# A change to a kernel

A Trainium2 kernel in Tile. Each change is traced through the code before it is run; then its result is given, and at the end why.

## The inputs

From the reference program:

~~~python
D_MODEL = 1024
BATCH = 1
SEQ = 512
DEPTH = 2
RMS_EPS = 1e-6
SSD_HEADS = 16
SSD_HEAD_DIM = 64
SSD_INNER = SSD_HEADS * SSD_HEAD_DIM
SSD_STATE = 128
SSD_GROUPS = 4
SSD_CONV = 4
SSD_CHUNK = 128
SSD_CONV_DIM = SSD_INNER + 2 * SSD_GROUPS * SSD_STATE
GLA_HEADS = 4
GLA_DK = 64
GLA_DV = 128
GLA_KEY = GLA_HEADS * GLA_DK
GLA_VAL = GLA_HEADS * GLA_DV
GLA_RANK = 16
GLA_TAU = 16.0
GLA_CHUNK = 16
ATT_PATTERNS = ((128, 1), (512, 4), (2048, 16))
ATT_GROUPS = 3
ATT_HEADS_PER_GROUP = 4
ATT_HEADS = ATT_GROUPS * ATT_HEADS_PER_GROUP
ATT_HEAD_DIM = 128
ATT_OUT = ATT_HEADS_PER_GROUP * ATT_HEAD_DIM
ATT_BLOCK = 128
ROPE_THETA = 10000.0
N_BRANCH = 3
BRANCH_WIDTHS = (SSD_INNER, GLA_VAL, ATT_OUT)
BRANCH_TOTAL = SSD_INNER + GLA_VAL + ATT_OUT
IN_WIDTHS = (SSD_INNER, SSD_CONV_DIM, SSD_HEADS, GLA_KEY, GLA_KEY, GLA_VAL, GLA_RANK, GLA_VAL,
             3 * ATT_HEADS * ATT_HEAD_DIM, N_BRANCH * D_MODEL)
IN_COLS = sum(IN_WIDTHS)
FFN_HIDDEN = 2816
FFN_CONV = 3
~~~

## The kernel

This version passes the check below.

~~~python
import math
from collections import deque
from contextlib import ExitStack
import numpy as np
import concourse.bass as bass
import concourse.tile as tile
from concourse import mybir
from concourse._compat import with_exitstack
F32 = mybir.dt.float32
F32R = mybir.dt.float32r
I32 = mybir.dt.int32
U8 = mybir.dt.uint8
AF = mybir.ActivationFunctionType
ALU = mybir.AluOpType
AX = mybir.AxisListType
PSUM = bass.MemoryType.PSUM
P = 128
T = 512
D = 1024
KD = D // P
EPS = 1e-6
NEG = -1.0e30
C_Z, C_XBC, C_DT, C_GQ, C_GK, C_GV, C_GLR, C_GR, C_QKV, C_GATE = (
    0, 1024, 3072, 3088, 3344, 3600, 4112, 4128, 4640, 9248)
FFN = 2816
KF = FFN // P
ATT_C = 1.0 / math.sqrt(128.0)
O_N1, O_N2, O_SCW, O_SCB, O_SNW, O_GB, O_GNW, O_FCW, O_FCB, N_PC = (
    0, 8, 16, 80, 96, 104, 106, 107, 173, 195)
def weight_plan(depth):
    plan = []
    for l in range(depth):
        def cm(name, blocks):
            assert len(blocks) == 8
            plan.append(("cm", name, l, tuple(blocks)))
        def tm(col0):
            for k in range(0, KD, 2):
                plan.append(("tm", "w_in", l, (k, col0)))
        def col(name, col0):
            cm(name, [(k, col0) for k in range(KD)])
        for g in range(3):
            tm(C_QKV + 3072 + 512 * g)
        for h in range(4):
            for g in range(3):
                for s in range(2):
                    col("w_in", C_QKV + 1536 * s + (4 * g + h) * P)
        plan.append(("small", "w_in", l, None))
        for m in range(2):
            col("w_in", C_GQ + m * P)
            col("w_in", C_GK + m * P)
        tm(C_GV)
        tm(C_GR)
        for m in range(0, KD, 2):
            col("w_in", C_GATE + 2 * D + m * P)
            col("w_in", C_GATE + 2 * D + (m + 1) * P)
            cm("w_branch", [(12 + k, (m + j) * P) for j in range(2) for k in range(4)])
        for gp in range(2):
            tm(C_Z + 512 * gp)
            for g in (2 * gp, 2 * gp + 1):
                col("w_in", C_XBC + (8 + g) * P)
                col("w_in", C_XBC + (12 + g) * P)
                col("w_in", C_XBC + 2 * g * P)
                col("w_in", C_XBC + (2 * g + 1) * P)
            for m in range(4 * gp, 4 * gp + 4, 2):
                col("w_in", C_GATE + D + m * P)
                col("w_in", C_GATE + D + (m + 1) * P)
                cm("w_branch", [(8 + k, (m + j) * P) for j in range(2) for k in range(4)])
        for m in range(KD):
            col("w_in", C_GATE + m * P)
        for m in range(KD):
            col("w_branch", m * P)
        for m in range(KD):
            col("w_out", m * P)
        for j in range(KF):
            col("ffn_up", j * P)
            col("ffn_up", FFN + j * P)
        down = [(k, m * P) for m in range(KD) for k in range(KF)]
        for i in range(0, len(down), 8):
            cm("ffn_down", down[i:i + 8])
    return plan
def shape_constants():
    f = np.float32
    half = 64
    inv = (10000.0 ** (-np.arange(half, dtype=np.float64) / half)).astype(f)
    ang = (np.arange(T, dtype=f)[None, :] * inv[:, None]).astype(np.float64)
    cos, sin = np.cos(ang).astype(f), np.sin(ang).astype(f)
    rope = np.stack([np.concatenate([cos, cos]), np.concatenate([-sin, sin])], axis=1)
    i = np.arange(P)
    ident = np.eye(P, dtype=f)
    tri = (i[:, None] <= i[None, :]).astype(f)
    strict = (i[:, None] > i[None, :]).astype(f)
    mats = np.stack([ident, tri, strict], axis=1)
    m0 = np.full((P, 256), NEG, f)
    m0[:, :128][i[None, :] >= i[:, None]] = 0.0
    m0[:, 128:][i[None, :] <= i[:, None]] = 0.0
    m12 = np.full((P, 256), NEG, f)
    m12[:, :128][i[None, :] <= i[:, None]] = 0.0
    m12[:, 128:][(i[None, :] <= i[:, None]) & ((i[:, None] - i[None, :]) % 4 == 0)] = 0.0
    amask = np.stack([m0, m12], axis=1)
    to_res = (i[:, None] // 4 == i[None, :] % 32).astype(f)
    sel = np.stack([to_res, to_res.T], axis=1)
    is_r = (i[:, None] % 4 == np.arange(4)[None, :]).astype(f)
    is_b = (i[:, None] // 32 == np.arange(4)[None, :]).astype(f)
    own = np.stack([is_r, is_b], axis=1)
    own64 = np.concatenate([i[:, None] % 16 == np.arange(16)[None, :],
                            i[:, None] % 64 // 16 == np.arange(4)[None, :]], axis=1).astype(f)
    lev = np.zeros((P, 7, 64), f)
    for n in range(7):
        L = 1 << n
        c = np.arange(64)
        lev[:, n] = (i[:, None] // (2 * L) == c[None, :] // L) & (i[:, None] % (2 * L) < L)
    return {"rope": rope, "mats": mats, "amask": amask, "sel": sel, "own": own, "own64": own64, "lev": lev}
FORCED = []
BACC = {"dynamic_dma_scratch_size": 1024}
@with_exitstack
def hybrid_decoder(ctx: ExitStack, tc: tile.TileContext, ins, out):
    nc = tc.nc
    depth = ins["pc"].shape[0]
    plan = weight_plan(depth)
    pos = [0]
    ids = [0]
    def nm(s):
        ids[0] += 1
        return f"{s}_{ids[0]}"
    cp = ctx.enter_context(tc.tile_pool(name="cp", bufs=1))
    lp = ctx.enter_context(tc.tile_pool(name="lp", bufs=1))
    raw_p = ctx.enter_context(tc.tile_pool(name="raw", bufs=3))
    wgt_p = ctx.enter_context(tc.tile_pool(name="wgt", bufs=3))
    big_p = ctx.enter_context(tc.tile_pool(name="big", bufs=54))
    sml_p = ctx.enter_context(tc.tile_pool(name="sml", bufs=20))
    psum_p = ctx.enter_context(tc.tile_pool(name="psum", bufs=8, space=PSUM))
    def big(shape, dt=F32, n="b"):
        return big_p.tile(shape, dt, tag="b", name=nm(n))
    def sml(shape, dt=F32, n="s"):
        return sml_p.tile(shape, dt, tag="s", name=nm(n))
    def pp():
        return psum_p.tile([P, 512], F32, tag="ps", name=nm("pp"))
    def mx():
        return psum_p.tile([P, 512], F32, tag="ps", name=nm("mx"))
    V, A, PE = nc.vector, nc.scalar, nc.tensor
    large = deque()
    def flush():
        while large:
            o, l, r, start, stop = large.popleft()
            PE.matmul(o, lhsT=l, rhs=r, start=start, stop=stop)
    def follow():
        if large:
            o, l, r, start, stop = large.popleft()
            PE.matmul(o, lhsT=l, rhs=r, start=start, stop=stop)
    def mm(o, l, r, start, stop):
        PE.matmul(o, lhsT=l, rhs=r, start=start, stop=stop)
        follow()
    def transpose(o, i, idn):
        PE.transpose(o, i, idn)
        follow()
    def mm3(o, l, r, start, stop):
        large.append((o, l[0], r[0], start, False))
        large.append((o, l[0], r[1], False, False))
        large.append((o, l[1], r[0], False, stop))
    def f(ap):
        return ap.bitcast(F32)
    sides = []
    now = [0]
    def tick():
        now[0] = pos[0]
        for s in list(sides):
            if s[1] <= now[0]:
                step(s)
    def step(s):
        try:
            s[1] = now[0] + next(s[0])
        except StopIteration:
            sides.remove(s)
    def side(gen, lag):
        s = [gen, now[0] + lag]
        sides.append(s)
        return s
    def soon(fn):
        def once():
            fn()
            return
            yield
        side(once(), 1)
    def finish(s):
        while s in sides:
            FORCED.append((now[0], s[0].__name__))
            step(s)
    raws, units = [], []
    def fetch(n):
        while len(raws) < min(n, len(plan)):
            r = raw_p.tile([P, 1024], F32, tag="raw", name=nm("raw"))
            nc.sync.dma_start(out=r, in_=ins["wall"][len(raws)])
            raws.append(r)
    def parts(n):
        while len(units) < min(n, len(plan)):
            r = raws[len(units)]
            h = wgt_p.tile([P, 1024], F32R, tag="wh", name=nm("wh"))
            A.copy(h, r)
            lo = wgt_p.tile([P, 1024], F32R, tag="wl", name=nm("wl"))
            V.tensor_sub(lo, r, f(h))
            units.append((h, lo))
    def unit(kind):
        u = pos[0]
        assert plan[u][0] == kind, (plan[u], kind)
        pos[0] += 1
        fetch(u + 5)
        parts(u + 3)
        return units[u]
    def run():
        tick()
        flush()
    def proj_cm(o, rhs, kind="cm"):
        h, lo = unit(kind)
        for k in range(KD):
            s = slice(k * P, (k + 1) * P)
            mm3(o, (h[:, s], lo[:, s]), rhs[k], k == 0, k == KD - 1)
        run()
    def proj_tm(cols, pre=None):
        o = [pp() for _ in range(4)]
        for k in range(0, KD, 2):
            if pre and k == 0:
                pre()
            h, lo = unit("tm")
            for kk in range(2):
                s = slice(kk * 512, (kk + 1) * 512)
                for c in range(4):
                    l = (xh[k + kk][:, cols(c)], xl[k + kk][:, cols(c)])
                    mm3(o[c], l, (h[:, s], lo[:, s]), k + kk == 0, k + kk == KD - 1)
            run()
        return o
    def blk(c):
        return slice(c * P, (c + 1) * P)
    def res(r):
        return bass.ds(r, P, step=4)
    mats = cp.tile([P, 3, P], F32, name="mats")
    amask = cp.tile([P, 2, 256], F32, name="amask")
    sel = cp.tile([P, 2, P], F32, name="sel")
    own = cp.tile([P, 2, 4], F32, name="own")
    lev = cp.tile([P, 7, 256], U8, name="lev")
    xs = [cp.tile([P, T], F32, name=f"x{m}") for m in range(KD)]
    pcs, rows, gws = [], [], []
    for l in range(depth):
        pcs.append(cp.tile([P, N_PC], F32, name=f"pc{l}"))
        rows.append(cp.tile([P, 48], F32, name=f"rows{l}"))
        gws.append(cp.tile([16, 256], F32, name=f"gw{l}"))
    fnw = cp.tile([P, KD], F32, name="fnw")
    ident, tri, strict = mats[:, 0], mats[:, 1], mats[:, 2]
    ident_r = cp.tile([P, P], F32R, name="ident_r")
    own64 = cp.tile([P, 20], F32, name="own64")
    own_c = cp.tile([P, 4, P], F32R, name="own_c")
    later = cp.tile([P, T], F32R, name="later")
    ones = cp.tile([P, P], F32, name="ones")
    V.memset(ones, 1.0)
    def constants():
        for t, n in ((mats, "mats"), (own64, "own64"), (amask, "amask"), (sel, "sel"), (own, "own"), (fnw, "fnw")):
            nc.sync.dma_start(out=t, in_=ins[n])
        for l in range(depth):
            if l:
                nc.sync.dma_start(out=pcs[l], in_=ins["pc"][l])
            nc.sync.dma_start(out=rows[l], in_=ins["rows"][l].partition_broadcast(P))
            nc.sync.dma_start(out=gws[l], in_=ins["gw"][l])
        levf = big([P, 7, 64], n="levf")
        nc.sync.dma_start(out=levf, in_=ins["lev"])
        for n in range(7):
            V.tensor_copy(lev[:, n].rearrange("p (c i) -> p c i", c=4), levf[:, n:n + 1].to_broadcast([P, 4, 64]))
        V.tensor_copy(ident_r, ident)
        V.tensor_copy(own_c, own64[:, 16:20].unsqueeze(2).to_broadcast([P, 4, P]))
        V.tensor_scalar(later.rearrange("p (h t) -> p h t", h=4), strict.unsqueeze(1).to_broadcast([P, 4, P]), NEG, None, ALU.mult)
    xh = [cp.tile([P, T], F32R, name=f"xh{m}") for m in range(KD)]
    xl = [cp.tile([P, T], F32R, name=f"xl{m}") for m in range(KD)]
    xhl = list(zip(xh, xl))
    rstdB = cp.tile([P, T], F32, name="rstdB")
    rs = cp.tile([P, 8], F32, name="rs")
    hr = cp.tile([P, 4], F32, name="hr")
    def rsqrt(dst, t, n):
        i = sml([P, n], I32)
        V.tensor_scalar(i, t.bitcast(I32), 1, None, ALU.logical_shift_right)
        V.tensor_scalar(i, i, -1, 0x5F3759DF, ALU.mult, ALU.add)
        y = i.bitcast(F32)
        for it in range(3):
            a = sml([P, n])
            V.tensor_mul(a, y, y)
            V.scalar_tensor_tensor(a, a, -0.5, t, ALU.mult, ALU.mult)
            o = dst if it == 2 else sml([P, n])
            V.scalar_tensor_tensor(o, a, 1.5, y, ALU.add, ALU.mult)
            y = o
    def split(h, lo, src, w):
        A.activation(h, src, AF.Copy, scale=w)
        V.scalar_tensor_tensor(lo, src, w, f(h), ALU.mult, ALU.subtract)
    def square(m, acc):
        if m == 0:
            A.activation(acc, xs[m], AF.Square)
        else:
            sq = big([P, T], n="sq")
            A.activation(sq, xs[m], AF.Square)
            V.tensor_add(acc, acc, sq)
    def norm_split(m, w):
        split(xh[m], xl[m], xs[m], w[:, m:m + 1])
    def norm_stats(acc, both):
        n = 8 if both else 4
        ss = mx()
        for c in range(n):
            mm(ss[:, c:c + 1], acc[:, blk(c) if c < 4 else res(c - 4)], ones[:, 0:1], True, True)
        return factors(ss, n)
    def factors(ss, n):
        t = sml([P, n])
        V.tensor_scalar(t, ss[:, :n], 1.0 / D, EPS, ALU.mult, ALU.add)
        rsqrt(rs[:, :n], t, n)
        if n == 8:
            V.tensor_scalar(hr, rs[:, :4], 0.5, None, ALU.mult)
        dg = big([P, T], n="dg")
        for c in range(4):
            V.tensor_scalar(dg[:, blk(c)], ident, rs[:, c:c + 1], None, ALU.mult)
        return dg
    def norm_side(acc, both):
        dg = norm_stats(acc, both)
        yield 1
        b = mx()
        mm(b, ones, dg, True, True)
        A.copy(rstdB, b)
    def attention(yh, yl, pre):
        vt = []
        for g in range(3):
            o = proj_tm(blk, pre) if g == 0 else proj_tm(res)
            tl = []
            for c in range(4):
                v = big([P, T], n="v")
                j = c if g == 0 else 4 + c
                A.activation(v, o[c], AF.Copy, scale=rs[:, j:j + 1])
                tl.append(v)
            vt.append(tl)
        cosR, sinR = big([P, T], n="cosR"), big([P, T], n="sinR")
        for i, t in enumerate((cosR, sinR)):
            nc.sync.dma_start(out=t, in_=ins["rope"][:, i])
            V.tensor_mul(t, t, rstdB)
        return [side(attention_head(h, vt, rope_proj(cosR, sinR), yh[h], yl[h]), 2) for h in range(4)]
    def rope_proj(cosR, sinR):
        qk = []
        for g in range(3):
            for s in range(2):
                o = pp()
                proj_cm(o, xhl)
                sw = big([P, T], n="sw")
                A.copy(sw[:64], o[64:])
                A.copy(sw[64:], o[:64])
                a = big([P, T], n="ra")
                V.tensor_mul(a, o, cosR)
                V.tensor_mul(sw, sw, sinR)
                t = big([P, T], n="qk")
                tv = t if g == 0 else t.rearrange("p (r i) -> p i r", r=4)
                av = a if g == 0 else a.rearrange("p (i r) -> p i r", r=4)
                sv = sw if g == 0 else sw.rearrange("p (i r) -> p i r", r=4)
                V.tensor_add(tv, av, sv)
                qk.append(t)
        return qk
    def attention_head(h, vt, qk, yh, yl):
        hc = blk(h)
        st = [sml([P, 2, 4], n="st") for _ in range(2)]
        pr = []
        for d in range(2):
            for half in range(2):
                s = mx()
                for j in range(2):
                    n = 2 * half + j
                    if d == 0:
                        lo = 0 if n else P
                        mm(s[:, 256 * j + lo:256 * j + 256], qk[0][:, blk(n)],
                           qk[1][:, P * n - P + lo:P * n + P], True, True)
                    else:
                        for g in range(2):
                            mm(s[:, 256 * j + P * g:256 * j + P * g + P], qk[2 + 2 * g][:, blk(n)],
                               qk[3 + 2 * g][:, blk(n)], True, True)
                p = big([P, 2, 256], n="pr")
                for j in range(2):
                    n = 2 * half + j
                    lo = P if (d == 0 and n == 0) else 0
                    V.tensor_tensor_reduce(p[:, j, lo:], s[:, 256 * j + lo:256 * j + 256], amask[:, d, lo:],
                                           1.0, NEG, ALU.add, ALU.max, st[d][:, 0, n:n + 1])
                pr.append(p)
        for d in range(2):
            nb = sml([P, 4], n="nb")
            V.tensor_scalar(nb, st[d][:, 0], -ATT_C, None, ALU.mult)
            for n in range(4):
                lo = P if (d == 0 and n == 0) else 0
                p = pr[2 * d + n // 2][:, n % 2, lo:]
                A.activation(p, p, AF.Exp, bias=nb[:, n:n + 1], scale=ATT_C, accum_out=st[d][:, 1, n:n + 1])
        ex = sml([P, 4, 2, 4], n="ex")
        for kd in range(2):
            V.tensor_mul(ex[:, :, kd], st[0][:, kd].unsqueeze(2).to_broadcast([P, 4, 4]),
                         own[:, 0].unsqueeze(1).to_broadcast([P, 4, 4]))
        yield 2
        x0 = mx()
        mm(x0[:, :32], sel[:, 0], ex.rearrange("p b a r -> p (b a r)"), True, True)
        s0b = sml([P, 4, 8], n="s0b")
        V.tensor_mul(s0b, x0[:, :32].rearrange("p (b k) -> p b k", b=4),
                     own[:, 1].unsqueeze(2).to_broadcast([P, 4, 8]))
        s0 = sml([P, 2, 4], n="s0")
        V.tensor_reduce(s0.rearrange("p a b -> p (a b)"), s0b.rearrange("p b k -> p k b"), AX.X, ALU.add)
        mxx = sml([P, 4], n="mxx")
        V.tensor_tensor(mxx, s0[:, 0], st[1][:, 0], ALU.max)
        df = sml([P, 2, 4], n="df")
        V.tensor_sub(df[:, 0], s0[:, 0], mxx)
        V.tensor_sub(df[:, 1], st[1][:, 0], mxx)
        A.activation(df, df, AF.Exp, scale=ATT_C)
        den = sml([P, 2, 4], n="den")
        V.tensor_mul(den[:, 0], s0[:, 1], df[:, 0])
        V.tensor_mul(den[:, 1], st[1][:, 1], df[:, 1])
        V.tensor_add(den[:, 0], den[:, 0], den[:, 1])
        V.reciprocal(den[:, 0], den[:, 0])
        V.tensor_mul(df, df, den[:, 0:1].to_broadcast([P, 2, 4]))
        back = sml([P, 4, 4], n="back")
        V.tensor_mul(back, df[:, 0].unsqueeze(2).to_broadcast([P, 4, 4]),
                     own[:, 1].unsqueeze(1).to_broadcast([P, 4, 4]))
        yield 1
        x1 = mx()
        mm(x1[:, :16], sel[:, 1], back.rearrange("p r b -> p (r b)"), True, True)
        w0r = sml([P, 4, 4], n="w0r")
        V.tensor_mul(w0r, x1[:, :16].rearrange("p (r b) -> p r b", r=4),
                     own[:, 0].unsqueeze(2).to_broadcast([P, 4, 4]))
        w0 = sml([P, 4], n="w0")
        V.tensor_reduce(w0, w0r.rearrange("p r b -> p b r"), AX.X, ALU.add)
        for d in range(2):
            for n in range(4):
                lo = P if (d == 0 and n == 0) else 0
                p = pr[2 * d + n // 2][:, n % 2, lo:]
                w = w0[:, n:n + 1] if d == 0 else df[:, 1, n:n + 1]
                V.tensor_scalar(p, p, w, None, ALU.mult)
        yield 1
        pt = []
        for d in range(2):
            for half in range(2):
                q = mx()
                for n in range(4):
                    if d == 0 and half == 0 and n == 0:
                        continue
                    transpose(q[:, blk(n)], pr[2 * d + n // 2][:, n % 2, half * P:half * P + P], ident)
                t = big([P, T], n="pt")
                lo = 1 if (d == 0 and half == 0) else 0
                if d == 0:
                    tv = t.rearrange("p (b r j) -> p b j r", b=4, r=4)[:, lo:]
                    qv = q.rearrange("p (b j r) -> p b j r", b=4, r=4)[:, lo:]
                else:
                    tv, qv = t, q
                (V.tensor_copy if half else A.copy)(tv, qv)
                pt.append(t)
        yield 1
        o = mx()
        for g in range(2):
            for r in range(4):
                mm(o[:, blk(r)], vt[1 + g][r][:, hc], pt[2 + g][:, blk(r)], g == 0 and r == 0, False)
        ov = o.rearrange("p (r b j) -> p b r j", r=4, b=4)
        for half in range(2):
            for b in range(1 - half, 4):
                mm(ov[:, b], vt[0][b - 1 + half][:, hc],
                   pt[half][:, blk(b)].rearrange("p (r j) -> p r j", r=4), False, half == 1 and b == 3)
        on = o.rearrange("p (r i) -> p r i", r=4)
        A.copy(yh.rearrange("p (i r) -> p r i", r=4), on)
        V.tensor_sub(yl.rearrange("p (i r) -> p r i", r=4), on, f(yh).rearrange("p (i r) -> p r i", r=4))
    def small_proj():
        o = pp()
        proj_cm(o, xhl, "small")
        gd = big([64, T], n="gd")
        V.tensor_mul(gd, o[:64], rstdB[:64])
        return gd
    def gla_decay(l, gd, las):
        pc, gw = pcs[l], gws[l]
        for m in range(2):
            o = mx()
            mm(o, gw[:, blk(m)], gd[:16], True, True)
            p0, p1 = big([P, T], n="p0"), big([P, T], n="p1")
            V.tensor_scalar(p0, o, pc[:, O_GB + m:O_GB + m + 1], None, ALU.add)
            V.tensor_scalar(p1, p0, 0.0, None, ALU.min)
            V.scalar_tensor_tensor(p0, p1, 2.0, p0, ALU.mult, ALU.subtract)
            las.append((p0, p1))
        for p0, p1 in las:
            A.activation(p0, p0, AF.Exp)
        for p0, p1 in las:
            A.activation(p0, p0, AF.Ln, bias=1.0)
        for p0, p1 in las:
            V.tensor_sub(p1, p1, p0)
        yield 1
    def gla(l, gd, yh, yl):
        pc = pcs[l]
        las = []
        d = side(gla_decay(l, gd, las), 1)
        qk = []
        for m in range(2):
            o = pp()
            proj_cm(o, xhl)
            q = big([P, T], n="gq")
            V.scalar_tensor_tensor(q, o, 0.125, rstdB, ALU.mult, ALU.mult)
            o = pp()
            proj_cm(o, xhl)
            k = big([P, T], n="gk")
            V.tensor_mul(k, o, rstdB)
            qk.append((q, k))
        vt, wt = [], []
        o = proj_tm(blk)
        for c in range(4):
            v = big([P, T], n="gv")
            A.activation(v, o[c], AF.Copy, scale=rs[:, c:c + 1])
            vt.append(v)
        o = proj_tm(blk)
        for c in range(4):
            w = big([P, T], n="gw")
            A.activation(w, o[c], AF.Tanh, scale=hr[:, c:c + 1])
            V.scalar_tensor_tensor(w, w, 1.0, o[c], ALU.add, ALU.mult)
            wt.append(w)
        finish(d)
        return [side(gla_pair(m, qk[m], las[m][1], vt, wt, pc, yh, yl), 1 + m) for m in range(2)]
    def gla_pair(m, qk, cum, vt, wt, pc, yh, yl):
        q, k = qk
        suf = big([P, T], n="suf")
        V.memset(suf, 0.0)
        ksb = [big([P, T], n="ksb") for _ in range(2)]
        qsb = [big([P, 2, 256], n="qsb") for _ in range(2)]
        for t in ksb + qsb:
            V.memset(t, 0.0)
        hp = [slice(0, 64), slice(64, 128)]
        S = [big([P, 2, 2, P], n="S") for _ in range(2)]
        X = []
        for j in range(2):
            o = mx()
            for c in range(4):
                mm(o[:, blk(c)], k[hp[j], blk(c)], q[hp[j], blk(c)], True, True)
            for x in range(2):
                V.tensor_mul(S[x][:, :, j], o[:, 256 * x:256 * x + 256].rearrange("p (c t) -> p c t", c=2),
                             ident.unsqueeze(1).to_broadcast([P, 2, P]))
        for n in range(9):
            L = 1 << n
            G = 256 // L
            def two(t):
                return t.rearrange("p (g w i) -> p g w i", g=G, w=2)
            cv, sv, qv, kv = two(cum), two(suf), two(q), two(k)
            ex = big([P, 2, 256], n="ex")
            e0, e1 = (ex[:, w].rearrange("p (g i) -> p g i", g=G) for w in range(2))
            A.activation(e1, cv[:, :, 1], AF.Exp, scale=1.0 / 16.0)
            qs = qsb[n % 2]
            for j in range(2):
                V.tensor_mul(qs[hp[j], j].rearrange("p (g i) -> p g i", g=G), qv[hp[j], :, 1], e1[hp[j]])
            ks = ksb[n % 2]
            if n == 0:
                V.tensor_copy(two(ks)[:, :, 0], kv[:, :, 0])
            else:
                A.activation(e0, sv[:, :, 0], AF.Exp, scale=1.0 / 16.0)
                V.tensor_mul(two(ks)[:, :, 0], kv[:, :, 0], e0)
            yield 2
            if n < 7:
                o = mx()
                for c in range(4):
                    mm(o[:, blk(c)].rearrange("p (j i) -> p j i", j=2), ks[:, blk(c)],
                       qs[:, :, c * 64:c * 64 + 64], True, True)
                for x in range(2):
                    V.copy_predicated(S[x].rearrange("p c j (g w i) -> p (c j g) w i", w=2, i=L)[:, :, 1],
                                      lev[:, n].rearrange("p (g i) -> p g i", i=L),
                                      o[:, 256 * x:256 * x + 256].rearrange("p (g i) -> p g i", i=L))
            else:
                o = [mx() for _ in range(n - 6)]
                w = 128 if n == 7 else 256
                for c in range(2):
                    b = o[0][:, 256 * c:256 * c + 256] if n == 7 else o[c]
                    mm(b.rearrange("p (j i) -> p j i", j=2), ks[:, blk(2 * c if n == 7 else c)],
                       qs[:, :, w * c:w * c + w] if n == 7 else qs, True, True)
                for b in o:
                    x = big([P, T], n="X")
                    A.copy(x, b)
                    X.append(x)
            if n < 8:
                V.tensor_add(sv[:, :, 0], sv[:, :, 0], cv[:, :, 1, L - 1:L].to_broadcast([P, G, L]))
                V.tensor_add(cv[:, :, 1], cv[:, :, 1], cv[:, :, 0, L - 1:L].to_broadcast([P, G, L]))
        yield 2
        ss = sml([P, 8], n="gss")
        os_ = []
        for c in range(4):
            if c % 2 == 0:
                ob = mx()
            for j in range(2):
                o = ob[:, (c % 2) * 256 + j * P:(c % 2) * 256 + j * P + P]
                terms = [(S[c // 2][:, c % 2, j], c)]
                if c % 2:
                    terms.append((X[0][:, 256 * (c // 2) + P * j:256 * (c // 2) + P * j + P], c - 1))
                if c >= 2:
                    terms += [(X[1 + s][:, 256 * j + (c - 2) * P:256 * j + (c - 2) * P + P], s) for s in range(2)]
                for i, (sT, s) in enumerate(terms):
                    mm(o, sT, vt[s][:, (2 * m + j) * P:(2 * m + j + 1) * P], i == 0, i == len(terms) - 1)
                os_.append(o)
        for i, o in enumerate(os_):
            jk = big([P, P], n="jk")
            A.activation(jk, o, AF.Square, accum_out=ss[:, i:i + 1])
        V.tensor_scalar(ss, ss, 1.0 / P, EPS, ALU.mult, ALU.add)
        ro = sml([P, 8], n="ro")
        rsqrt(ro, ss, 8)
        V.tensor_mul(ro.rearrange("p (c j) -> p c j", j=2), ro.rearrange("p (c j) -> p c j", j=2),
                     hr.unsqueeze(2).to_broadcast([P, 4, 2]))
        ys = []
        for c in range(4):
            y = big([P, 256], n="gy")
            for j in range(2):
                i = 2 * c + j
                V.scalar_tensor_tensor(y[:, blk(j)], os_[i], ro[:, i:i + 1],
                                       wt[c][:, (2 * m + j) * P:(2 * m + j + 1) * P], ALU.mult, ALU.mult)
            ys.append(y)
        yield 2
        for j in range(2):
            o = mx()
            for c in range(4):
                transpose(o[:, blk(c)], ys[c][:, blk(j)], ident)
            split(yh[2 * m + j], yl[2 * m + j], o, pc[:, O_GNW:O_GNW + 1])
    def ssd_decay(l, gd, dec):
        n = 64
        rw = rows[l]
        nA = sml([P, 16], n="nA")
        A.activation(nA, rw[:, 16:32], AF.Exp)
        o = mx()
        for c in range(4):
            transpose(o[:, 16 * c:16 * c + 16], gd[32:48, blk(c)], ident[32:48, 32:48])
        pre = sml([P, 4, 16], n="pre")
        V.tensor_add(pre, o[:, :64].rearrange("p (c h) -> p c h", c=4), rw[:, :16].unsqueeze(1).to_broadcast([P, 4, 16]))
        pre = pre.rearrange("p a b -> p (a b)")
        mn = sml([P, n], n="mn")
        V.tensor_scalar(mn, pre, 0.0, None, ALU.min)
        u = sml([P, n], n="u")
        V.scalar_tensor_tensor(u, mn, 2.0, pre, ALU.mult, ALU.subtract)
        A.activation(u, u, AF.Exp)
        rd = sml([P, n], n="rd")
        V.tensor_scalar(rd, u, 2.0, None, ALU.add)
        V.reciprocal(rd, rd)
        z = sml([P, n], n="z")
        V.tensor_mul(z, u, rd)
        z2 = sml([P, n], n="z2")
        V.tensor_mul(z2, z, z)
        p = sml([P, n], n="p")
        V.tensor_scalar(p, z2, 1.0 / 17.0, None, ALU.mult)
        for c in (15.0, 13.0, 11.0, 9.0, 7.0, 5.0, 3.0):
            V.scalar_tensor_tensor(p, p, 1.0 / c, z2, ALU.add, ALU.mult)
        V.scalar_tensor_tensor(p, p, 1.0, z, ALU.add, ALU.mult)
        dt = lp.tile([P, 64], F32, tag="dt", name=nm("dt"))
        V.tensor_sub(mn, pre, mn)
        V.scalar_tensor_tensor(dt, p, 2.0, mn, ALU.mult, ALU.add)
        a = sml([P, n], n="a")
        V.scalar_tensor_tensor(a.rearrange("p (c h) -> p c h", h=16), dt.rearrange("p (c h) -> p c h", h=16), -1.0,
                               nA.unsqueeze(1).to_broadcast([P, 4, 16]), ALU.mult, ALU.mult)
        yield 4
        o = mx()
        mm(o[:, 0:64], tri, a, True, True)
        mm(o[:, 64:128], strict, a, True, True)
        mm(o[:, 128:192], ones, a, True, True)
        e = lp.tile([P, 3, 64], F32, tag="dec", name=nm("dec"))
        A.activation(e.rearrange("p a b -> p (a b)"), o[:, :192], AF.Exp)
        dte = lp.tile([P, 64], F32, tag="dte", name=nm("dte"))
        V.tensor_mul(dte, dt, e[:, 1])
        ac2 = big([P, 2, 64], n="ac2")
        V.tensor_copy(ac2, o[:, 0:64].unsqueeze(1).to_broadcast([P, 2, 64]))
        nac = lp.tile([P, 64], F32, tag="nac", name=nm("nac"))
        V.tensor_scalar(nac, o[:, 0:64], -1.0, None, ALU.mult)
        yield 1
        o = mx()
        transpose(o[:, :P], ac2.rearrange("p a b -> p (a b)"), ident)
        z = lp.tile([P, P], F32R, tag="acr", name=nm("acr"))
        A.copy(z, o[:, :P])
        V.tensor_sub(z[64:], o[64:, :P], f(z)[64:])
        dec.extend([dt, nac, z, e, dte])
    def halved(l):
        cw = lp.tile([P, 80], F32, tag="scw", name=nm("scw"))
        V.tensor_scalar(cw, pcs[l][:, O_SCW:O_SCW + 80], 0.5, None, ALU.mult)
        return cw
    def conv_silu(o, width, w, b, dst):
        x = big([P, T], n="cx")
        V.tensor_mul(x, o, rstdB)
        v = big([P, T], n="cv")
        A.activation(v, x, AF.Identity, bias=b, scale=w(width - 1))
        for i in range(1, width):
            V.scalar_tensor_tensor(v[:, i:], x[:, :T - i], w(width - 1 - i), v[:, i:], ALU.mult, ALU.add)
        def end():
            A.activation(x, v, AF.Tanh)
            V.scalar_tensor_tensor(dst, x, 1.0, v, ALU.add, ALU.mult)
        return end
    def ssd_half(l, gp, dec, yh, yl):
        o = proj_tm(blk)
        wt = []
        for c in range(4):
            w = big([P, T], n="zw")
            A.activation(w, o[c], AF.Tanh, scale=hr[:, c:c + 1])
            V.scalar_tensor_tensor(w, w, 1.0, o[c], ALU.add, ALU.mult)
            wt.append(w)
        cw = halved(l)
        out = []
        for g in (2 * gp, 2 * gp + 1):
            ch = []
            for i in (8 + g, 12 + g, 2 * g, 2 * g + 1):
                o = pp()
                proj_cm(o, xhl)
                t = big([P, T], n="xbc")
                soon(conv_silu(o, 4, lambda j: cw[:, 4 * i + j:4 * i + j + 1], cw[:, 64 + i:65 + i], t))
                ch.append(t)
            zw = [w[:, (g % 2) * 256:(g % 2) * 256 + 256] for w in wt]
            out.append(side(ssd_group(l, g, dec, ch, zw, yh, yl), 3))
        return out
    def bc4(ap):
        return ap.unsqueeze(2).to_broadcast([P, 4, 64])
    def ssd_group(l, g, dec, ch, zw, yh, yl):
        dt, nac, acr, e, dte = dec
        pc, rw = pcs[l], rows[l]
        bT, cT, x0, x1 = ch
        xg = big([P, 4, P], F32R, n="xg")
        V.tensor_mul(xg, f(acr).unsqueeze(1).to_broadcast([P, 4, P]),
                     own64[:, 4 * g:4 * g + 4].unsqueeze(2).to_broadcast([P, 4, P]))
        yield 1
        def hs(t, c):
            return t[:, c * 16 + 4 * g:c * 16 + 4 * g + 4]
        xdt, xd, xe = [], [], []
        for cc in range(2):
            o = mx()
            for c in range(2):
                for i, x in enumerate((x0, x1)):
                    transpose(o[:, 256 * c + P * i:256 * c + P * i + P], x[:, blk(2 * cc + c)], ident)
            td, tD, te = big([P, 2, 256], n="xdt"), big([P, 2, 256], n="xD"), big([P, 2, 256], n="xe")
            for c in range(2):
                ov = o[:, 256 * c:256 * c + 256].rearrange("p (h d) -> p h d", h=4)
                def v4(t):
                    return t[:, c].rearrange("p (h d) -> p h d", h=4)
                V.tensor_mul(v4(td), ov, bc4(hs(dt, 2 * cc + c)))
                V.tensor_mul(v4(tD), ov, bc4(rw[:, 32 + 4 * g:36 + 4 * g]))
                if 2 * cc + c < 3:
                    V.tensor_mul(v4(te), ov, bc4(hs(dte, 2 * cc + c)))
                xdt.append(td[:, c])
                xd.append(tD[:, c])
                xe.append(te[:, c])
        yield 1
        o = mx()
        for c in range(3):
            transpose(o[:, blk(c)], bT[:, blk(c)], ident)
        bt = big([P, 384], n="bt")
        A.copy(bt, o[:, :384])
        o = mx()
        for c in range(4):
            mm(o[:, blk(c)], bT[:, blk(c)], cT[:, blk(c)], True, True)
        cb = big([P, 4, P], n="cb")
        A.copy(cb.rearrange("p c t -> p (c t)"), o)
        ss = sml([P, 4], n="sss")
        ys = []
        def chunk(c, mt, prev):
            yd = mx()
            for h in range(4):
                mm(yd[:, 64 * h:64 * h + 64], mt[:, h], xdt[c][:, 64 * h:64 * h + 64], True, True)
            if c:
                mm(yd[:, 256:512], cT[:, blk(c)], prev, True, True)
            if c < 3:
                so = mx()
                mm(so[:, :256], bt[:, blk(c)], xe[c], True, True)
            y = big([P, 256], n="sy")
            V.tensor_add(y, yd[:, :256], xd[c])
            if c:
                t1 = big([P, 4, 64], n="t1")
                V.tensor_mul(t1, yd[:, 256:512].rearrange("p (h d) -> p h d", h=4), bc4(hs(e[:, 0], c)))
                V.tensor_add(y, y, t1.rearrange("p a b -> p (a b)"))
            nx = None
            if c < 3:
                nx = big([P, 256], n="prev")
                if c == 0:
                    V.tensor_copy(nx, so[:, :256])
                else:
                    V.tensor_mul(nx.rearrange("p (h d) -> p h d", h=4), prev.rearrange("p (h d) -> p h d", h=4),
                                 bc4(hs(e[:, 2], c)))
                    V.tensor_add(nx, nx, so[:, :256])
            V.scalar_tensor_tensor(y, y, hr[:, c:c + 1], zw[c], ALU.mult, ALU.mult)
            jk = big([P, 256], n="jk")
            A.activation(jk, y, AF.Square, accum_out=ss[:, c:c + 1])
            ys.append(y)
            return nx
        yield 1
        prev = None
        mts = []
        for c in range(6):
            if c < 4:
                sg = mx()
                mm(sg, own_c[:, c], xg.rearrange("p a b -> p (a b)"), True, False)
                mm(sg, ident_r, later, False, True)
                mt = big([P, 4, P], n="M")
                for h in range(4):
                    A.activation(mt[:, h], sg[:, blk(h)], AF.Exp, bias=nac[:, 16 * c + 4 * g + h:16 * c + 4 * g + h + 1])
                V.tensor_mul(mt, mt, cb[:, c:c + 1].to_broadcast([P, 4, P]))
                mts.append(mt)
            if c > 1:
                prev = chunk(c - 2, mts[c - 2], prev)
            yield 1
        V.tensor_scalar(ss, ss, 1.0 / 256.0, EPS, ALU.mult, ALU.add)
        ro = sml([P, 4], n="sro")
        rsqrt(ro, ss, 4)
        for c in range(4):
            A.activation(ys[c], ys[c], AF.Copy, scale=ro[:, c:c + 1])
        yield 2
        for i in range(2):
            o = mx()
            for c in range(4):
                transpose(o[:, blk(c)], ys[c][:, blk(i)], ident)
            split(yh[2 * g + i], yl[2 * g + i], o, pc[:, O_SNW + 2 * g + i:O_SNW + 2 * g + i + 1])
    def gate():
        o = pp()
        proj_cm(o, xhl)
        th = big([P, T], n="th")
        V.tensor_mul(th, o, rstdB)
        soon(lambda: A.activation(th, th, AF.Tanh, scale=0.5))
        return th
    def branch(yhl, merged, ksz, ms, ths=None, last=None):
        step = 8 // ksz
        for m0 in range(ms[0], ms[1], step):
            if ths is None:
                ths = [gate() for _ in range(step)]
            th, ths = ths[:step], ths[step:] or None
            h, lo = unit("cm")
            us = [pp() for _ in range(step)]
            for j in range(step):
                for k in range(ksz):
                    s = blk(j * ksz + k)
                    mm3(us[j], (h[:, s], lo[:, s]), yhl[k], k == 0, k == ksz - 1)
            run()
            for j in range(step):
                m = m0 + j
                o = us[j]
                if merged[m] is None:
                    merged[m] = big([P, T], n="mg")
                    V.scalar_tensor_tensor(merged[m], th[j], 1.0, o, ALU.add, ALU.mult)
                else:
                    t = th[j]
                    V.scalar_tensor_tensor(t, t, 1.0, o, ALU.add, ALU.mult)
                    if last is None:
                        V.tensor_add(merged[m], merged[m], t)
                    else:
                        V.tensor_add(t, merged[m], t)
                        mh, ml = last[m]
                        A.activation(mh, t, AF.Copy, scale=0.5)
                        V.scalar_tensor_tensor(ml, t, 0.5, f(mh), ALU.mult, ALU.subtract)
    def pairs(n, s):
        return [big([P, T], F32R, n=s + "h") for _ in range(n)], [big([P, T], F32R, n=s + "l") for _ in range(n)]
    ctx.enter_context(tc.manual_schedule(engines={mybir.EngineType.PE}))
    def new_acc():
        return lp.tile([P, T], F32, tag="acc", name=nm("acc"))
    def first():
        acc = new_acc()
        nc.sync.dma_start(out=pcs[0], in_=ins["pc"][0])
        for m in range(KD):
            nc.sync.dma_start(out=xs[m], in_=ins["xT"][:, m])
            if m in (0, 3, 7):
                fetch(1 + (m + 1) // 4)
        constants()
        for m in range(KD):
            norm_split(m, pcs[0][:, O_N1:O_N1 + 8])
            if m in (0, 2):
                parts(1 + m // 2)
        for m in range(KD):
            square(m, acc)
        side(norm_side(acc, True), 4)
    for l in range(depth):
        pc = pcs[l]
        merged = [None] * KD
        ya = pairs(4, "ya")
        att = attention(*ya, first if l == 0 else None)
        gd = small_proj()
        yg = pairs(4, "yg")
        gl = gla(l, gd, *yg)
        dec = []
        sd = side(ssd_decay(l, gd, dec), 1)
        for s in att:
            finish(s)
        branch(list(zip(*ya)), merged, 4, (0, KD))
        ysd = pairs(8, "ys")
        ss = ssd_half(l, 0, dec, *ysd)
        for s in gl:
            finish(s)
        branch(list(zip(*yg)), merged, 4, (0, 4))
        ss += ssd_half(l, 1, dec, *ysd)
        branch(list(zip(*yg)), merged, 4, (4, KD))
        ths = [gate() for _ in range(KD)]
        for s in ss:
            finish(s)
        mhl = list(zip(*pairs(8, "mg")))
        branch(list(zip(*ysd)), merged, 8, (0, KD), ths, mhl)
        acc = new_acc()
        for m in range(KD):
            o = pp()
            proj_cm(o, mhl)
            V.tensor_add(xs[m], xs[m], o)
            norm_split(m, pc[:, O_N2:O_N2 + 8])
            square(m, acc)
        side(norm_side(acc, False), 2)
        cw = lp.tile([P, 88], F32, tag="fcw", name=nm("fcw"))
        V.tensor_scalar(cw, pc[:, O_FCW:O_FCW + 88], 0.5, None, ALU.mult)
        hhl = []
        for j in range(KF + 1):
            if j < KF:
                og, ov = pp(), pp()
                proj_cm(og, xhl)
                proj_cm(ov, xhl)
                nxt = (j, og, ov)
            if j:
                i, og, ov = last
                s = big([P, T], n="fs")
                conv_silu(og, 3, lambda t: cw[:, 3 * i + t:3 * i + t + 1], cw[:, 66 + i:67 + i], s)()
                V.tensor_mul(s, s, ov)
                h, lo = big([P, T], F32R, n="hh"), big([P, T], F32R, n="hl")
                A.copy(h, s)
                V.tensor_sub(lo, s, f(h))
                hhl.append((h, lo))
            last = nxt
        acc = new_acc()
        end = l + 1 == depth
        idx = 0
        for m in range(KD):
            o = pp()
            for k in range(KF):
                if idx % 8 == 0:
                    run()
                    wh, wl = unit("cm")
                s = blk(idx % 8)
                mm3(o, (wh[:, s], wl[:, s]), hhl[k], k == 0, k == KF - 1)
                idx += 1
            run()
            t = big([P, T], n="dn")
            V.tensor_mul(t, o, rstdB)
            V.tensor_add(xs[m], xs[m], t)
            if not end:
                norm_split(m, pcs[l + 1][:, O_N1:O_N1 + 8])
                square(m, acc)
            elif m < KD - 1:
                square(m, acc)
                A.activation(xs[m], xs[m], AF.Copy, scale=fnw[:, m:m + 1])
        if not end:
            side(norm_side(acc, True), 2)
    sq = big([P, T], n="sq")
    A.activation(sq, xs[KD - 1], AF.Square)
    ss = mx()
    for c in range(4):
        mm(ss[:, c:c + 1], acc[:, blk(c)], ones[:, 0:1], c == 0, False)
    for c in range(4):
        mm(ss[:, c:c + 1], sq[:, blk(c)], ones[:, 0:1], False, c == 3)
    A.activation(xs[KD - 1], xs[KD - 1], AF.Copy, scale=fnw[:, KD - 1:KD])
    dg = factors(ss, 4)
    b = mx()
    mm(b, ones, dg, True, True)
    for m in range(KD):
        V.tensor_mul(xs[m], xs[m], b)
        (nc.sync if m % 2 else A).dma_start(out=out[:, m], in_=xs[m])
    assert pos[0] == len(plan)
def lay_out(inputs):
    a = {k: np.asarray(v) for k, v in inputs.items()}
    depth = a["w_in"].shape[0]
    plan = weight_plan(depth)
    wall = np.empty((len(plan), P, 1024), np.float32)
    for u, (kind, name, l, what) in enumerate(plan):
        w = a[name][l]
        if kind == "cm":
            v = wall[u].reshape(P, 8, P)
            for i, (k, c) in enumerate(what):
                v[:, i] = w[k * P:(k + 1) * P, c:c + P]
        elif kind == "small":
            v = wall[u].reshape(P, KD, P)
            v[:] = 0.0
            v[:, :, 0:16] = w[:, C_GLR:C_GLR + 16].reshape(KD, P, 16).transpose(1, 0, 2)
            v[:, :, 32:48] = w[:, C_DT:C_DT + 16].reshape(KD, P, 16).transpose(1, 0, 2)
        else:
            k, c = what
            wall[u].reshape(P, 2, 512)[:] = w[k * P:(k + 2) * P, c:c + 512].reshape(2, P, 512).transpose(1, 0, 2)
    def chan(v):
        return v.reshape(v.shape[0], -1, P).transpose(0, 2, 1)
    def taps(v):
        d, t, n = v.shape
        return v.transpose(0, 2, 1).reshape(d, n // P, P, t).transpose(0, 2, 1, 3).reshape(d, P, -1)
    pc = np.concatenate([chan(a["norm1_w"]), chan(a["norm2_w"]), taps(a["ssd_conv_w"]), chan(a["ssd_conv_b"]),
                         chan(a["ssd_norm_w"]), chan(a["gla_gate_b"]), chan(a["gla_norm_w"]), taps(a["ffn_conv_w"]),
                         chan(a["ffn_conv_b"])], axis=2)
    o = {
        "wall": wall,
        "xT": a["x"][0].T.reshape(KD, P, T).transpose(1, 0, 2),
        "pc": pc,
        "rows": np.concatenate([a["ssd_dt_bias"], a["ssd_a_log"], a["ssd_d"]], axis=1),
        "gw": a["gla_gate_w"],
        "fnw": chan(a["final_norm_w"][None])[0],
    }
    o.update(shape_constants())
    return {k: np.ascontiguousarray(v) for k, v in o.items()}
def kernel(**inputs):
    import concourse.bacc as _bacc
    from concourse.bass_utils import run_bass_kernel_spmd as _run
    arrays = lay_out(inputs)
    nc = _bacc.Bacc("TRN2", target_bir_lowering=False, num_devices=1, **BACC)
    args = {n: nc.dram_tensor(f"in_{n}", a.shape, mybir.dt.from_np(a.dtype), kind="ExternalInput").ap()
            for n, a in arrays.items()}
    out = nc.dram_tensor("out_0_dram", (P, KD, T), F32, kind="ExternalOutput").ap()
    with tile.TileContext(nc) as tc:
        hybrid_decoder(tc, args, out)
    r = _run(nc, [{f"in_{n}": a for n, a in arrays.items()}], core_ids=[0])
    y = r.results[0]["out_0_dram"]
    return np.ascontiguousarray(y.transpose(1, 0, 2).reshape(D, T).T)[None]
~~~

## The check

Each version is built for the chip and then run in the instruction-level simulator with its race detector on. The run must end, and the outputs must be finite and agree with the reference within bounds. A version can fail by a data race, a semaphore race, a deadlock, NaN or inf, wrong values, a read of memory that it has not written, or a refusal by the build. The simulator fills memory that was never written with NaN and refuses most reads of bytes that still belong to an earlier tile. Tile gives a tile its slot at its first write; tiles of one tag take their slots in the order in which the code first writes them, while other ready work may be reordered; a deadlock over slots is found when the kernel is built.

## Change 1, to the kernel above

~~~diff
--- before.py
+++ after.py
@@ -20,6 +20,7 @@
 KD = D // P
 EPS = 1e-6
 NEG = -1.0e30
+BIG = 3.0e38
 C_Z, C_XBC, C_DT, C_GQ, C_GK, C_GV, C_GLR, C_GR, C_QKV, C_GATE = (
     0, 1024, 3072, 3088, 3344, 3600, 4112, 4128, 4640, 9248)
 FFN = 2816
@@ -245,10 +246,8 @@
         gws.append(cp.tile([16, 256], F32, name=f"gw{l}"))
     fnw = cp.tile([P, KD], F32, name="fnw")
     ident, tri, strict = mats[:, 0], mats[:, 1], mats[:, 2]
-    ident_r = cp.tile([P, P], F32R, name="ident_r")
     own64 = cp.tile([P, 20], F32, name="own64")
     own_c = cp.tile([P, 4, P], F32R, name="own_c")
-    later = cp.tile([P, T], F32R, name="later")
     ones = cp.tile([P, P], F32, name="ones")
     V.memset(ones, 1.0)
     def constants():
@@ -263,9 +262,7 @@
         nc.sync.dma_start(out=levf, in_=ins["lev"])
         for n in range(7):
             V.tensor_copy(lev[:, n].rearrange("p (c i) -> p c i", c=4), levf[:, n:n + 1].to_broadcast([P, 4, 64]))
-        V.tensor_copy(ident_r, ident)
         V.tensor_copy(own_c, own64[:, 16:20].unsqueeze(2).to_broadcast([P, 4, P]))
-        V.tensor_scalar(later.rearrange("p (h t) -> p h t", h=4), strict.unsqueeze(1).to_broadcast([P, 4, P]), NEG, None, ALU.mult)
     xh = [cp.tile([P, T], F32R, name=f"xh{m}") for m in range(KD)]
     xl = [cp.tile([P, T], F32R, name=f"xl{m}") for m in range(KD)]
     xhl = list(zip(xh, xl))
@@ -736,7 +733,7 @@
         for c in range(4):
             mm(o[:, blk(c)], bT[:, blk(c)], cT[:, blk(c)], True, True)
         cb = big([P, 4, P], n="cb")
-        A.copy(cb.rearrange("p c t -> p (c t)"), o)
+        V.tensor_mul(cb, o.rearrange("p (c t) -> p c t", c=4), tri.unsqueeze(1).to_broadcast([P, 4, P]))
         ss = sml([P, 4], n="sss")
         ys = []
         def chunk(c, mt, prev):
@@ -774,12 +771,11 @@
         for c in range(6):
             if c < 4:
                 sg = mx()
-                mm(sg, own_c[:, c], xg.rearrange("p a b -> p (a b)"), True, False)
-                mm(sg, ident_r, later, False, True)
+                mm(sg, own_c[:, c], xg.rearrange("p a b -> p (a b)"), True, True)
                 mt = big([P, 4, P], n="M")
                 for h in range(4):
                     A.activation(mt[:, h], sg[:, blk(h)], AF.Exp, bias=nac[:, 16 * c + 4 * g + h:16 * c + 4 * g + h + 1])
-                V.tensor_mul(mt, mt, cb[:, c:c + 1].to_broadcast([P, 4, P]))
+                V.scalar_tensor_tensor(mt, mt, BIG, cb[:, c:c + 1].to_broadcast([P, 4, P]), ALU.min, ALU.mult)
                 mts.append(mt)
             if c > 1:
                 prev = chunk(c - 2, mts[c - 2], prev)
~~~

### Trace

1. The diff in order:
   - It adds `BIG = 3.0e38`.
   - It drops the `cp` tiles `ident_r` and `later`.
   - It drops their two VectorE fills in `constants`.
   - `cb` (tag `b`, [128,4,128]) is filled by `V.tensor_mul` of PSUM `o` with `tri`, not by `A.copy`.
   - `sg` (tag `ps`, one bank) gets one matmul with flags True, True, where it had two.
   - `mt` is updated by `scalar_tensor_tensor` with min then mult.

2. Are the dropped names read elsewhere? `ident_r` and `later` stood only in `mm(sg, ident_r, later, False, True)`, which is gone. `strict` still feeds `mm(o[:, 64:128], strict, a, True, True)`, and `NEG` still serves `amask` and `tensor_tensor_reduce`. SBUF falls by 512 + 2048 = 2560 bytes per partition. No name dangles.

3. Is the mask the right way round? `tri = (i[:, None] <= i[None, :])` is 1 where partition s <= column t. `cb` comes from `mm(o[:, blk(c)], bT[:, blk(c)], cT[:, blk(c)], ...)`, so partition is source s and column is target t. The removed `later` put -1e30 where `strict` holds, at s > t, the exact complement. At s=0,t=0 the factor is 1; at s=64,t=63 it is 0; at s=127,t=127 it is 1. The diagonal stays.

4. Shapes and ports of the new `cb` line: `o.rearrange("p (c t) -> p c t", c=4)` is [128,4,128], and `tri.unsqueeze(1).to_broadcast([P, 4, P])` matches. One input is PSUM and the other SBUF; the Trainium skill's PSUM page allows VectorE one PSUM tensor input. The output is fp32 SBUF. `tri` is in `mats`, loaded by DMA in `constants`, whose call in `first` precedes this line, so Tile tracks the dependency. The four matmuls each write 128 columns of `o`, 512 in all, so every byte read is written.

5. Accumulation in `sg`: `own_c[:, c]` is [128,128] and `xg` flattened is [128,512], so the sole matmul covers all 512 columns of the bank. `start` True means the skill's PSUM page has it overwrite and set bits, so nothing needs the second matmul. For head h it gives ac[t], high part from rows 0 to 63 and low part from rows 64 to 127. The bank's reader is still the four `A.activation` calls.

6. Does one fewer `mm` leave a queued large matmul unissued? Each `mm` pops at most one entry by `follow`; `run` does `tick()` and then `flush()`, which drains the rest. Through `finish`, `large` is already empty. For c=0, c=2 and c=3 one pop moves later, in the same FIFO order, into the large group's own bank. At c=4 and c=5 no `sg` is made, as before. Slot order among `ps` tiles follows the same sequence of first writes for side work. A large output may be first written one matmul later, yet its readers still come after `run`, and the `sg` reader does not depend on it. No cycle appears.

7. Does exp now overflow? Its argument is ac[t] - ac[s]. `a` is -dt times exp(a_log), so ac falls with t. For s <= t the argument is at most about 0 and exp about 1, untouched by min with 3e38. For s > t it is positive, with up to 127 steps summed. Beyond about 88.7 fp32 exp gives inf in `mt`. The input distributions of `ssd_dt_bias` and `ssd_a_log` are not printed, so overflow is plausible, not proved.

8. What becomes of that inf? `V.scalar_tensor_tensor(mt, mt, BIG, cb..., ALU.min, ALU.mult)` evaluates min(inf, 3e38) = 3e38 first, since 3e38 is below 3.4e38. Then 3e38 times a zero of `cb` is 0, possibly signed. Without the clamp inf*0 would be NaN; with it none arises. `cb` zeros come from finite products times 0. The matmuls in `chunk` then read finite `mt`. A transient inf would matter only if the run objected to intermediate tiles; the stated check names finite outputs.

9. Legality of the in-place form: out and in0 are the same [128,4,128] tile in the same order, and in1 is another tile, broadcast by step 0. BIG is an fp32 immediate. Both SBUF inputs start at partition 0, so the quadrant hazard of the skill's VectorE page is absent. Chunk c reads `cb[:, c:c+1]` for c = 0 to 3 only.

10. Weighing: mask direction, coverage, PE order and names close. The riskiest access is the `mt` read holding possible inf, closed for values by the min against `BIG` before the multiply. A remaining risk is a check on the intermediate inf. The forecast is a pass, with that reservation.

Verdict before the run: it passes the check (chance of passing: 68 in 100).

### Result

The version produced NaN or inf.

~~~text
NonfiniteError: dt.float32@mx_785_4064_set+256:[[512, 128], [1, 128]]_acted has 1109 nonfinite elements, 6.768798828125%
~~~

## Trying a fix

Steps 7, 8 and 10 named it: the Exp overflows before `BIG` clamps. Offset 256 is `sg[:, blk(2)]`, head 2; 1109 of its 128 x 128 elements, 6.77%, are nonfinite, evidently in the activation's result. The exponent, bias included, must be bounded before Exp.

~~~diff
--- before.py
+++ after.py
@@ -775,5 +775,6 @@
                 mt = big([P, 4, P], n="M")
                 for h in range(4):
-                    A.activation(mt[:, h], sg[:, blk(h)], AF.Exp, bias=nac[:, 16 * c + 4 * g + h:16 * c + 4 * g + h + 1])
+                    V.tensor_scalar(mt[:, h], sg[:, blk(h)], nac[:, 16 * c + 4 * g + h:16 * c + 4 * g + h + 1], 0.0, ALU.add, ALU.min)
+                    A.activation(mt[:, h], mt[:, h], AF.Exp)
                 V.scalar_tensor_tensor(mt, mt, BIG, cb[:, c:c + 1].to_broadcast([P, 4, P]), ALU.min, ALU.mult)
                 mts.append(mt)
~~~

The exponent is at most 0, so Exp gives at most 1. Kept entries change only where rounding made them slightly positive; dropped ones still meet a zero of `cb`. The later min against `BIG` becomes harmless. No tile or matmul is added. The remaining risk is `tensor_scalar` taking a [128,1] pointer beside an immediate, a mix not printed elsewhere, and the changed reader of `sg`. A pass is likely. Chance of passing: 90 in 100.

The patched version passed the check.

The run confirms that bounding the exponent before Exp cures the fault, and that `tensor_scalar` takes the mixed pointer and immediate; the patched version was not run on a chip. The mask after Exp and the dropped `later` matmul stay. What it gives up is the bias fused into the activation: each head now takes a VectorE pass first. The min against `BIG` is left without work, as Exp now gives at most 1.

## Why change 1 failed

The deciding rule comes from the run: the activation's own result is tested for finiteness even when a later instruction would remove the inf. A clamp that reads the result therefore comes too late. Before the change, `later` added -1e30 to the exponent at s > t, so those exps were zero and the activation's result stayed finite.

On a chip, not run, the clamp of the failing version precedes the multiply, so inf or a huge finite value should become 3e38 and then 0 against the zeros of `cb`. Likely only the checker objects.

The trace in hindsight. Step 7 found the overflow correctly. Step 8 then set it aside: "A transient inf would matter only if the run objected to intermediate tiles; the stated check names finite outputs." Step 10 kept it only as a reservation. The check also lists "NaN or inf" among the ways to fail, without limiting it to outputs. The constant `BIG`, added only to clamp exp results, showed that values above 3e38 were expected. With the check's wording, that made the activation the likeliest place of failure. The sizes of `dt` and `a_log` are not printed, so the overflow was strongly indicated rather than computable; step 7 said so fairly.

Step 6 is wrong in a detail. It lists c=0, c=2 and c=3 for the lost `mm`, but all four trips c=0 to c=3 lose one, each with one call of `follow`. Its conclusion about order is unaffected. The mask direction, the coverage of the bank and the 2560 bytes recount correctly.

To carry over. When a change moves a causal mask from before an exp to after it, bound the exp's argument in the masked half before or at the activation wherever it can grow large enough to overflow. A clamp in the next instruction does not help where the exp's own result is tested for inf.
